# A change to a kernel

A Trainium2 kernel in Tile. Each change is traced through the code before it is run; then its result is given, and at the end why.

## The inputs

From the reference program:

~~~python
D_MODEL = 1024
BATCH = 1
SEQ = 256
DEPTH = 2
GRID_W = 64
CTX_LEN = 256
EPS = 1e-6
N_MOD = 6
ATTN_HEADS = 8
ATTN_KV_HEADS = 2
HEAD_DIM = 64
AXIS_DIM = HEAD_DIM // 2
ROPE_THETA = 10000.0
Q_BLOCK = 128
SSM_HEADS = 8
SSM_HEAD_DIM = 64
SSM_D_INNER = SSM_HEADS * SSM_HEAD_DIM
SSM_GROUPS = 2
SSM_STATE = 64
SSM_CONV_W = 3
SSM_CHUNK = 128
SSM_CONV_DIM = SSM_D_INNER + 2 * SSM_GROUPS * SSM_STATE
Q_DIM = ATTN_HEADS * HEAD_DIM
KV_DIM = ATTN_KV_HEADS * HEAD_DIM
IDX_K = Q_DIM
IDX_V = IDX_K + KV_DIM
IDX_Z = IDX_V + KV_DIM
IDX_XBC = IDX_Z + SSM_D_INNER
IDX_DT = IDX_XBC + SSM_CONV_DIM
IN_PROJ_DIM = IDX_DT + 2 * SSM_HEADS
MIX_OUT_DIM = Q_DIM + SSM_D_INNER
SC_CONV_W = 3
FFN_HIDDEN = -(-(8 * D_MODEL) // (3 * 256)) * 256
N_EVEN = (DEPTH + 1) // 2
N_ODD = DEPTH // 2
DEPTH_2 = 1
HG_HEADS = 4
HG_HEAD_DIM = 128
HG_WIDTH = HG_HEADS * HG_HEAD_DIM
DN_HEADS = 4
DN_HEAD_DIM = 128
DN_WIDTH = DN_HEADS * DN_HEAD_DIM
MIX_WIDTH = HG_WIDTH + DN_WIDTH
HG_CHUNK = 32
def setup_inputs(seed=0):
    out = dict(first_inputs(seed))
    for name, value in second_inputs(seed + 1).items():
        if name != "x":
            out[name + "_2"] = value
    return out
def setup_inputs(seed=0):
    import zlib
    import numpy as np
    out = dict(_drawn_inputs(seed))
    spreads = {}
    factors = {'ctx': 2.712,
     'hy_q_norm': 8.0,
     'hy_k_norm': 8.0,
     'hy_conv_b': 5.29,
     'hy_d_skip': 5.712,
     'hy_ssm_norm': 3.952,
     'ctx_2': 4.111,
     'c_ctx_2': 6.227,
     'norm1_w_2': 8.0,
     'norm2_w_2': 5.552,
     'hg_norm_w_2': 8.0,
     'dn_norm_w_2': 8.0,
     'b_group_2': 8.0,
     'b_expert_2': 53.019,
     'final_norm_w_2': 7.98}
    for name, (base, spread) in spreads.items():
        noise = np.random.default_rng([zlib.crc32(name.encode()), seed]).standard_normal(out[name].shape)
        drawn = base * np.exp(spread * noise) if base else spread * noise
        out[name] = jnp.asarray(drawn.astype(out[name].dtype))
    for name, factor in factors.items():
        out[name] = (out[name] * factor).astype(out[name].dtype)
    return out
~~~

## The kernel

This version passes the check below. Parts that the changes do not touch are left out, as marked.

~~~python
from contextlib import ExitStack
import numpy as np
import concourse.bass as bass
import concourse.tile as tile
from concourse import mybir
from concourse._compat import with_exitstack
F32 = mybir.dt.float32
F32R = mybir.dt.float32r
U32 = mybir.dt.uint32
I32 = mybir.dt.int32
AF = mybir.ActivationFunctionType
ALU = mybir.AluOpType
AX = mybir.AxisListType
PSUM = bass.MemoryType.PSUM
DRAM = bass.MemoryType.DRAM
P = 128
D = 1024
KT = D // P
EPS = 1e-6
_COLS = [
    ("c1", 8), ("c1c", 8), ("c2", 8), ("c2c", 8),
    ("nm0", 8), ("nm1", 8), ("nf0", 8), ("nf1", 8), ("n12", 8), ("n22", 8),
    ("hcw", 18), ("hcb", 6), ("dsk", 4), ("ssn", 4), ("dtw", 128),
    ("scw", 24), ("lb", 8), ("dcw", 108), ("rw", 160), ("abw", 128),
]
_ROWS = [
    ("qn", 64), ("kn", 64), ("dtb", 16), ("alog", 16), ("hgn", 128), ("dnn", 128),
    ("ddtb", 8), ("dalog", 8), ("bge", 20),
# ... lines 29 to 35 stand in the diff
    for n, w in spec:
        out[n] = (o, w)
        o += w
    return out, o
_COFF, _CW = _offsets(_COLS)
_ROFF, _RW = _offsets(_ROWS)
_SOFF, _SW = _offsets(_CST)
_BIG = ["x", "ctx", "ctx_2", "ada_w", "ffn_w_gate", "ffn_w_up", "ffn_w_down", "hy_w_in", "hy_w_out",
        "sc_w_in", "sc_w_out", "w_mod_2", "w_in_2", "w_out_2", "w_gate_2", "w_up_2", "w_down_2"]
_SHAPES = {
    "x": (256, D), "ctx": (256, D), "ctx_2": (256, D), "ada_w": (2, D, 6 * D),
    "ffn_w_gate": (2, D, 2816), "ffn_w_up": (2, D, 2816), "ffn_w_down": (2, 2816, D),
    "hy_w_in": (D, 2064), "hy_w_out": (D, D), "sc_w_in": (D, 3 * D), "sc_w_out": (D, D),
    "w_mod_2": (D, 6 * D), "w_in_2": (D, 4624), "w_out_2": (D, D),
    "w_gate_2": (16, D, 512), "w_up_2": (16, D, 512), "w_down_2": (16, 512, D),
}
def _constants():
    s = np.arange(P)[:, None]
    t = np.arange(P)[None, :]
    c = np.zeros((P, _SW), np.float32)
    def put(name, v):
        o, w = _SOFF[name]
        c[:, o:o + w] = np.asarray(v, np.float32).reshape(P, w)
    put("ident", s == t)
    put("ui", s <= t)
    put("li", s >= t)
    put("us", s < t)
    put("ls", s > t)
    put("ones", np.ones((P, P)))
    tok = np.arange(256, dtype=np.float32)
    row, col = np.floor(tok / 64), tok % 64
    inv = (1.0 / (np.float32(10000.0) ** (np.arange(0, 32, 2, dtype=np.float32) / np.float32(32)))).astype(np.float32)
    ang = np.concatenate([row[:, None] * inv, col[:, None] * inv], axis=-1).astype(np.float32)
    cosd = np.repeat(np.cos(ang), 2, axis=-1).astype(np.float32)
    sind = np.repeat(np.sin(ang), 2, axis=-1).astype(np.float32)
    sind[:, 0::2] *= -1.0
    put("cos", cosd.reshape(2, P, 64).transpose(1, 0, 2))
    put("sin", sind.reshape(2, P, 64).transpose(1, 0, 2))
    sel = np.zeros((P, 4, 32), np.float32)
    for i in range(4):
        sel[i, i, 0:2] = 1.0
    put("sel", sel)
    xm = np.zeros((P, 7, P), np.float32)
# ... lines 79 to 85 stand in the diff
    out = {}
    for n in _BIG:
        out[n] = np.ascontiguousarray(a[n].reshape(_SHAPES[n]))
    def vec(v):
        return v.reshape(-1, P).T
    def mat(w):
        return w.reshape(KT, P, -1).transpose(1, 0, 2).reshape(P, -1)
    cols = {
        "c1": vec(a["c"]), "c1c": vec(a["c_ctx"]), "c2": vec(a["c_2"]), "c2c": vec(a["c_ctx_2"]),
        "nm0": vec(a["norm_mix"][0]), "nm1": vec(a["norm_mix"][1]),
        "nf0": vec(a["norm_ffn"][0]), "nf1": vec(a["norm_ffn"][1]),
        "n12": vec(a["norm1_w_2"]), "n22": vec(a["norm2_w_2"]),
        "hcw": a["hy_conv_w"][0].reshape(3, 6, P).transpose(2, 1, 0).reshape(P, 18),
        "hcb": vec(a["hy_conv_b"]), "dsk": vec(np.repeat(a["hy_d_skip"][0], 64)), "ssn": vec(a["hy_ssm_norm"]),
# ... lines 100 to 103 left out
        "rw": mat(np.concatenate([a["w_group_2"][0], a["w_expert_2"][0]], axis=1)),
        "abw": mat(a["w_in_2"][0][:, 4608:]),
    }
    out["cols"] = np.ascontiguousarray(np.concatenate([cols[n] for n, _ in _COLS], axis=1))
    rows = {
        "qn": a["hy_q_norm"], "kn": a["hy_k_norm"], "dtb": a["hy_dt_bias"], "alog": a["hy_a_log"],
        "hgn": a["hg_norm_w_2"], "dnn": a["dn_norm_w_2"], "ddtb": a["dn_dt_bias_2"], "dalog": a["dn_a_log_2"],
        "bge": np.concatenate([a["b_group_2"].ravel(), a["b_expert_2"].ravel()]),
    }
    out["fn"] = np.ascontiguousarray(np.stack([a["final_norm"], a["final_norm_w_2"]]))
    out["rows"] = np.ascontiguousarray(np.concatenate([rows[n].reshape(1, -1) for n, _ in _ROWS], axis=1))
    out["bias"] = np.ascontiguousarray(
        np.concatenate([a["ada_b"], a["b_mod_2"]], axis=0).reshape(3, 3, 4, 512))
    out["cst"] = _constants()
    return out
@with_exitstack
def tile_model(ctx: ExitStack, tc: tile.TileContext, aps: dict, out: bass.AP, dbg=None):
    nc = tc.nc
    stop = (dbg or {}).get("stop")
    cp = ctx.enter_context(tc.tile_pool(name="cp", bufs=1))
# ... lines 124 to 130 stand in the diff
    nc.sync.dma_start(cols_sb, aps["cols"])
    nc.sync.dma_start(cst, aps["cst"])
    nc.gpsimd.dma_start(rows_sb, aps["rows"].to_broadcast([P, _RW]))
    def col(n):
        o, w = _COFF[n]
        return cols_sb[:, o:o + w]
    def row(n):
        o, w = _ROFF[n]
        return rows_sb[:, o:o + w]
    def cs(n):
        o, w = _SOFF[n]
        return cst[:, o:o + w]
    ident, ones = cs("ident"), cs("ones")
# ... lines 144 to 146 left out
    def banks(**tags):
        pst.close()
        psum["pool"] = pst.enter_context(tc.tile_pool(name="ps" + "".join(tags), bufs=1, space=PSUM))
        psum["tags"] = tags
    banks(A=5, F=2, G=1)
    def bank(name="b", tag=None):
        t = tag or tagsel[0]
        return psum["pool"].tile([P, 512], F32, tag=t, name=name, bufs=psum["tags"][t])
    side = []
    rate = [1]
    def pool(name):
        return tc.tile_pool(name=name, bufs=1, side="right" if tagsel[0] == "F" else "left")
    def pump(n=1):
        for _ in range(n):
            if not side or tagsel[0] != "A":
                return
            tagsel[0] = "F"
            for _ in range(len(side)):
                g = side.pop(0)
                try:
                    r = next(g)
                    side.append(g)
# ... lines 169 to 173 left out
    def drain():
        while side:
            pump()
    def mm(o, l, r, start=True, stop=True):
        nc.tensor.matmul(o, l, r, start=start, stop=stop)
    def mm3(o, l, r, start, stop):
        mm(o, l[0], r[0], start, False)
        mm(o, l[0], r[1], False, False)
        mm(o, l[1], r[0], False, stop)
    def f32(a):
        return a.bitcast(F32)
    cidx = [0]
    def evict(o, i):
        cidx[0] += 1
        if cidx[0] % 2:
            nc.scalar.copy(o, i)
        else:
            nc.vector.tensor_copy(o, i)
    def split_to(hi, lo, src):
        nc.scalar.copy(hi, src)
        nc.vector.tensor_sub(lo, src, f32(hi))
    def raw_tile(src, a, n):
        raw = ring.tile([P, 2048], F32, tag="raw", name="raw", bufs=NRAW)
        v = raw[:, :a * n].rearrange("p (a n) -> p a n", a=a)
        nc.sync.dma_start(v, src)
        return v
    def wsplit(raw, a, n):
        r = 1024 // n
# ... lines 202 to 211 stand in the diff
    def wtile(src, a, n):
        r = wsplit(raw_tile(src, a, n), a, n)
        pump(rate[0])
        return r
    def wsrc(w, k0, nk, c0, n):
        return w[k0 * P:(k0 + nk) * P, c0:c0 + n].rearrange("(a p) n -> p a n", p=P)
    negh = cp.tile([P, 64], F32, name="negh")
    nc.gpsimd.memset(negh, -0.5)
    def rsq(o, i, scale, eps, shape=None):
        nc.gpsimd.tensor_scalar(o, i, scale, eps, op0=ALU.mult, op1=ALU.add)
        n = 1
        for s in o.shape[1:]:
            n *= s
        e = negh[:o.shape[0], :n]
        if len(o.shape) == 3:
            e = e.rearrange("p (a b) -> p a b", a=o.shape[1])
        nc.gpsimd.tensor_tensor(o, o, e, op=ALU.pow)
    states = ctx.enter_context(ExitStack())
    stp = states.enter_context(tc.tile_pool(name="states", bufs=1, side="right"))
    S = [stp.tile([P, 2, 4, P], F32, name=n) for n in ("Shg", "Sdn")]
    gvs = ctx.enter_context(ExitStack())
    gvp = gvs.enter_context(tc.tile_pool(name="gv", bufs=1, side="right"))
    csil = {}
    for s, (a, b) in (("1", ("c1", "c1c")), ("2", ("c2", "c2c"))):
        t = gvp.tile([P, KT, 32], F32, name="csil" + s)
        nc.gpsimd.memset(t, 0.0)
        nc.scalar.activation(t[:, :, 0], col(a), AF.Silu)
        nc.scalar.activation(t[:, :, 1], col(b), AF.Silu)
        csil[s] = t
    MATS = [(aps["ada_w"][0], "1"), (aps["ada_w"][1], "1"), (aps["w_mod_2"], "2")]
    def run(g):
        try:
            while True:
# ... lines 245 to 247 left out
    def gemv(m, s):
# ... lines 249 to 251 left out
        nc.gpsimd.dma_start(bs, aps["bias"][m, s])
        for kt in range(KT):
            raw = ring.tile([P, 2048], F32, tag="raw", name="raw", bufs=NRAW)
            nc.sync.dma_start(raw, w[kt * P:(kt + 1) * P, s * 2048:(s + 1) * 2048])
            for g in range(4):
                mm(o[32 * g:32 * g + 32, :], csil[cn][:, kt, :], raw[:, g * 512:(g + 1) * 512], kt == 0, False)
            yield
        for g in range(4):
            mm(o[32 * g:32 * g + 32, :], cs("sel")[:4, g * 32:(g + 1) * 32], bs, False, True)
        r = gvp.tile([P, 512], F32, tag="gvr", name="gvr", bufs=1)
        nc.scalar.copy(r, o)
        return r
    def gv_cols(r, nr, name):
        t = bank()
        for j in range(4):
            nc.tensor.transpose(t[:, j * P:(j + 1) * P], r[:, j * P:(j + 1) * P], ident)
        v = t.rearrange("p (j g r) -> p r g j", j=4, g=4)
        outs = []
        for i in range(nr):
            c = cp.tile([P, 4, 4], F32, name=f"{name}_{i}")
            nc.vector.tensor_copy(c, v[:, i])
            outs.append(c.rearrange("p g j -> p (g j)"))
# ... lines 274 to 282 left out
    MOD = {}
    def need(k):
        while k not in MOD:
# ... lines 286 to 298 left out
    def acol(sc, nw, name):
        a = cp.tile([P, 8], F32, name=name)
        nc.vector.scalar_tensor_tensor(a, sc, 1.0, nw, op0=ALU.add, op1=ALU.mult)
        return a
# ... lines 303 to 319 left out
    def norm_steps(a, sh, hi, lo, src=None, xsplit=None):
        with pool("nrm") as np_:
            if src is None:
                xs, rs = X, rstd_x()
            else:
                xs = []
# ... lines 326 to 334 left out
            for b in range(2):
                dg.append(np_.tile([P, P], F32, name=f"dg{b}"))
# ... lines 337 to 354 left out
    X = [cp.tile([P, D], F32, name=f"x{b}") for b in range(2)]
# ... lines 356 to 363 left out
    def out_proj(w, lh, ll, gd, first=None):
        with tc.tile_pool(name="op", bufs=1) as op:
            g = bc_row(gd, op)
            for n in range(2):
                o = [bank() for _ in range(2)]
                for k0 in (0, 4):
                    wt = first(n) if first is not None and k0 == 0 else wtile(wsrc(w, k0, 4, n * 512, 512), 4, 512)
# ... lines 371 to 377 left out
        if dbg is not None and name in dbg:
            nc.gpsimd.dma_start(dbg[name], ap)
    def hybrid(begin):
        w = aps["hy_w_in"]
        with ExitStack() as stack:
# ... lines 383 to 387 left out
            with tc.tile_pool(name="nrm0", bufs=1) as np_:
# ... lines 389 to 415 left out
            hs = proj.enter_context(tc.tile_pool(name="hys", bufs=1))
# ... lines 417 to 421 left out
                t = hs.tile([P, 512], F32, tag="rp", name="cv", bufs=3)
# ... lines 423 to 439 left out
            for f0, nf in ((4, 2), (0, 4)):
                o = [bank() for _ in range(nf)]
                nk = 4 if nf == 4 else 8
                for k0 in range(0, KT, nk):
                    wt = wtile(wsrc(w, k0, nk, 1280 + f0 * P, nf * P), nk, nf * P)
# ... lines 445 to 456 left out
                    nc.gpsimd.tensor_mul(rope_c[:, i, b, :], cs("cos")[:, b * 64:(b + 1) * 64], g)
# ... lines 458 to 465 left out
                t = hs.tile([P, 512], F32, tag="rp", name="rp", bufs=3)
# ... lines 467 to 474 left out
            wt = wtile(wsrc(w, 0, 8, 512, 256), 8, 256)
# ... lines 476 to 481 left out
            for b in range(4):
# ... lines 483 to 485 left out
                sq = hs.tile([P, 512], F32, tag="rp", name="sq", bufs=3)[:, :P].rearrange("p (h d) -> p h d", h=2)
# ... lines 487 to 493 left out
                k2 = hs.tile([P, 2, 2, 64], F32, tag="k2", name="k2", bufs=2)
# ... lines 495 to 508 left out
            for k0 in (0, 4):
                wt = wtile(wsrc(w, k0, 4, 0, 512), 4, 512)
# ... lines 511 to 517 left out
                sq = hs.tile([P, 8, 64], F32, tag="rp", name="sq", bufs=3)
# ... lines 519 to 533 left out
            for k0 in (0, 4):
                wt = wtile(wsrc(w, k0, 4, 768, 512), 4, 512)
# ... lines 536 to 548 left out
            at = stack.enter_context(tc.tile_pool(name="at", bufs=1))
# ... lines 550 to 607 left out
            def first(n):
                raw = ring.tile([P, 2048], F32, tag="raw", name="raw", bufs=NRAW)
# ... lines 610 to 616 left out
    def ssd(hp, xbc, dtT, gy):
# ... lines 618 to 692 left out
        for j in range(4):
            G = {}
            for dr in range(2):
# ... lines 696 to 710 left out
                last = (127, 128)[dr]
# ... lines 712 to 741 left out
        nc.scalar.activation(t, t, AF.Exp, scale=-1.0)
        nc.scalar.activation(t, t, AF.Ln, bias=1.0)
        nc.vector.scalar_tensor_tensor(o, x, 0.0, t, op0=ALU.max, op1=ALU.add)
    def ffn(i, a, sh):
        wg, wu, wd = aps["ffn_w_gate"][i], aps["ffn_w_up"][i], aps["ffn_w_down"][i]
        with tc.tile_pool(name=f"ff{i}", bufs=1) as fp:
# ... lines 748 to 750 left out
            with tc.tile_pool(name=f"fg{i}", bufs=1) as gp:
                ac = [gp.tile([P, D], F32, name=f"ac{b}") for b in range(2)]
                g2 = bc_row(need(f"g2_{i}"), gp)
                chunks = [(c * 512, 512) for c in range(5)] + [(2560, 256)]
                prev = None
                def down(c0, n, th, tl, last):
                    for nh in range(2):
                        o = [bank("do") for _ in range(2)]
                        wt = wtile(wsrc(wd, c0 // P, n // P, nh * 512, 512), n // P, 512)
                        for k in range(n // P):
                            for b in range(2):
                                mm3(o[b], (th[:, k, b * P:(b + 1) * P], tl[:, k, b * P:(b + 1) * P]),
                                    wt[k], k == 0, k == n // P - 1)
                        for b in range(2):
                            v = ac[b][:, nh * 512:(nh + 1) * 512]
                            x = X[b][:, nh * 512:(nh + 1) * 512]
                            if last:
                                residual(b, nh, o[b], g2, gp)
                            elif c0 == 0:
                                nc.scalar.copy(v, o[b])
                            else:
                                nc.vector.tensor_add(v, v, o[b])
                                if c0 == chunks[-2][0]:
                                    nc.vector.tensor_mul(v, v, g2[:, nh * 512:(nh + 1) * 512])
                                    nc.vector.tensor_add(x, x, v)
                for ci, (c0, n) in enumerate(chunks):
                    sl = []
                    for w in (wg, wu):
                        o = [bank("gu") for _ in range(2)]
                        nk = 4 if n == 512 else 8
                        for k0 in range(0, KT, nk):
                            wt = wtile(wsrc(w, k0, nk, c0, n), nk, n)
                            for k in range(nk):
                                for b in range(2):
                                    mm3(o[b][:, :n],
                                        (hi[:, k0 + k, b * P:(b + 1) * P], lo[:, k0 + k, b * P:(b + 1) * P]),
                                        wt[k], k0 + k == 0, k0 + k == KT - 1)
                        for b in range(2):
                            if w is wg:
                                t = gp.tile([P, 512], F32, tag=f"sl{b}", name="sl", bufs=1)
                                nc.scalar.activation(t[:, :n], o[b][:, :n], AF.Silu)
                                sl.append(t)
                            else:
                                nc.vector.tensor_mul(sl[b][:, :n], sl[b][:, :n], o[b][:, :n])
                    if prev is not None:
                        down(*prev, False)
                    th = gp.tile([P, 4, 256], F32R, tag="th", name="th", bufs=2)
                    tl = gp.tile([P, 4, 256], F32R, tag="tl", name="tl", bufs=2)
                    for b in range(2):
                        t = bank("tt")
                        for j in range(n // P):
                            nc.tensor.transpose(t[:, j * P:(j + 1) * P], sl[b][:, j * P:(j + 1) * P], ident)
                        tv = t[:, :n].rearrange("p (j t) -> p j t", t=P)
                        split_to(th[:, :n // P, b * P:(b + 1) * P], tl[:, :n // P, b * P:(b + 1) * P], tv)
                    prev = (c0, n, th, tl)
                down(*prev, True)
    def shortconv(a, sh, g1):
        w = aps["sc_w_in"]
        cw = col("scw").rearrange("p (f j) -> p f j", f=8)
        with tc.tile_pool(name="sc", bufs=1) as sc:
# ... lines 811 to 814 left out
            norm_mod(a, sh, hi, lo)
            for fg in range(4):
                o = []
                for i in (1, 2, 0):
                    wt = wtile(wsrc(w, 0, KT, i * D + fg * 256, 256), KT, 256)
                    q = bank()
                    for k in range(KT):
                        for f in range(2):
                            mm3(q[:, f * 256:(f + 1) * 256],
                                (wt[k][0][:, f * P:(f + 1) * P], wt[k][1][:, f * P:(f + 1) * P]),
                                (hi[:, k, :], lo[:, k, :]), k == 0 and f == 0, k == KT - 1 and f == 1)
                    o.append(q)
# ... lines 827 to 829 left out
                nc.scalar.copy(pf, o[0])
                nc.vector.tensor_mul(pf, pf, o[1])
                for f in range(2):
                    c = cw[:, fg * 2 + f, :]
                    nc.scalar.activation(y[:, f, :], p[:, f, :], AF.Copy, scale=c[:, 1:2])
                    nc.vector.scalar_tensor_tensor(y[:, f, 1:], p[:, f, :255], c[:, 0:1], y[:, f, 1:],
                                                   op0=ALU.mult, op1=ALU.add)
                    nc.vector.scalar_tensor_tensor(y[:, f, :255], p[:, f, 1:], c[:, 2:3], y[:, f, :255],
                                                   op0=ALU.mult, op1=ALU.add)
                yf = y.rearrange("p f t -> p (f t)")
# ... lines 840 to 849 stand in the diff
                if i == 0:
                    for n in range(2):
                        jk = fp.tile([P, 512], F32, tag="jk", name="jk", bufs=2)
                        square_sum(SSQ[:, b, n:n + 1], X[b][:, n * 512:(n + 1) * 512], jk)
    def proj_tok(w, c0, hi, lo):
        o = [bank() for _ in range(2)]
        for k0 in (0, 4):
            wt = wtile(wsrc(w, k0, 4, c0, 512), 4, 512)
            for k in range(4):
                for b in range(2):
                    mm3(o[b], (hi[:, k0 + k, b * P:(b + 1) * P], lo[:, k0 + k, b * P:(b + 1) * P]), wt[k],
                        k0 + k == 0, k0 + k == KT - 1)
            yield
        return o
    def proj_T(w, c0, hi, lo):
        o = [bank() for _ in range(2)]
        for k0 in (0, 4):
            wt = wtile(wsrc(w, k0, 4, c0, 512), 4, 512)
            for k in range(4):
                for f in range(4):
                    mm3(o[f // 2][:, (f % 2) * 256:(f % 2 + 1) * 256],
                        (wt[k][0][:, f * P:(f + 1) * P], wt[k][1][:, f * P:(f + 1) * P]),
                        (hi[:, k0 + k, :], lo[:, k0 + k, :]),
                        k0 + k == 0 and f % 2 == 0, k0 + k == KT - 1 and f % 2 == 1)
            yield
        return [q.rearrange("p (f t) -> p f t", f=2) for q in o]
    def log_forget(f, lf, kf):
        nc.scalar.activation(lf, f, AF.Abs)
        nc.scalar.activation(lf, lf, AF.Exp, scale=-1.0)
        nc.scalar.activation(lf, lf, AF.Ln, bias=1.0)
        nc.vector.scalar_tensor_tensor(kf, f, 0.0, lf, op0=ALU.max, op1=ALU.add)
        nc.vector.scalar_tensor_tensor(lf, f, 0.0, lf, op0=ALU.min, op1=ALU.subtract)
        nc.scalar.activation(kf, kf, AF.Exp, scale=-1.0)
    def flat(t):
        return t.rearrange("p a b -> p (a b)")
    def hg_ctx(hi, lo, S):
        w = aps["w_in_2"]
        with pool("hgc") as hp:
            v = [hp.tile([P, 512], F32, name=f"v{b}") for b in range(2)]
            o = yield from proj_tok(w, 512, hi, lo)
            for b in range(2):
                nc.scalar.copy(v[b], o[b])
            for dr in range(2):
# ... lines 893 to 898 left out
                for b in range(2):
                    o = bank()
                    cross = b == dr
                    mm(o, cs(("ls", "us")[dr]), lf[b], True, not cross)
# ... lines 903 to 913 left out
                nc.scalar.copy(S[:, dr].rearrange("p h e -> p (h e)"), o)
                yield
    def hg_tiles(hp):
        def big(n):
            return hp.tile([P, 4, 256], F32, name=n)
        A, U = [[big(f"{n}{d}") for d in range(2)] for n in "AU"]
# ... lines 920 to 922 left out
    def hg_raw(hi, lo, raw, i):
        U, q = raw[1:3]
# ... lines 925 to 931 left out
    def hg_gates(raw, hp, bufs):
        A, U = raw[:2]
        for fn, kw in ((AF.Abs, {}), (AF.Exp, dict(scale=-1.0)), (AF.Ln, dict(bias=1.0))):
# ... lines 935 to 955 left out
    def hg_core(A, U, q, v, g, S, mh, ml, res):
        with tc.tile_pool(name="hgl", bufs=1) as hp:
# ... lines 958 to 970 left out
            kk, k2 = big("kk"), big("qq")
# ... lines 972 to 976 left out
            for lv in range(8):
# ... lines 978 to 997 left out
                sh = list(abe.shape)
# ... lines 999 to 1037 left out
    def dn_conv(i, hi, lo, lat, res, dp, hp, bufs):
        cw = col("dcw").rearrange("p (f j) -> p f j", f=12)
        po = yield from proj_T(aps["w_in_2"], 2560 + 512 * i, hi, lo)
        raw = []
        for o in po:
            raw.append(hp.tile([P, 2, 256], F32, tag="scr", name="raw", bufs=bufs))
            evict(raw[-1], o)
        def taps():
            r = dp.tile([P, 4, 256], F32, tag="q" if i == 0 else "big", name=f"qkv{i}", bufs=1 if i == 0 else 2)
            for j, o in enumerate(raw):
                for f in range(2):
# ... lines 1049 to 1053 left out
                    ov = o[:, f, :].rearrange("p (r c) -> p r c", r=n)
                    ncl = 256 // n
                    for a in range(3):
                        for b in range(3):
# ... lines 1058 to 1061 left out
                            c0, c1 = max(0, -dc), ncl - max(0, dc)
# ... lines 1063 to 1085 left out
    def dn_core(res, S, lat, dp, both):
# ... lines 1087 to 1089 left out
        with pool("dn") as hp:
# ... lines 1091 to 1100 left out
            be = hp.tile([P, 2, 8], F32, name="be")
# ... lines 1102 to 1123 left out
            Y, AT, WT, A, Q = {}, {}, {}, {}, {}
# ... lines 1125 to 1169 left out
            def join(cs_, lv):
                m = 1 << lv
                gs = [(c, dr) for c in cs_ for dr in range(2)]
# ... lines 1173 to 1200 left out
            def weights(c):
                wt = dp.tile([P, 8, P], F32, tag="big", name="wT", bufs=2)
# ... lines 1203 to 1337 left out
    def mixer2(Shg, Sdn, a, sh):
        w = aps["w_in_2"]
        with tc.tile_pool(name="m2", bufs=1) as mp, tc.tile_pool(name="m2d", bufs=1, side="right") as dp:
# ... lines 1341 to 1345 left out
            with tc.tile_pool(name="hgr", bufs=1) as rp:
                hv = rp
                NS = 2
                raw = hg_tiles(rp)
                taps = run(dn_conv(1, hi, lo, True, res, dp, hv, NS))
                dn_gates(hi, lo, res, dp, hv)
                dn = dn_core(res, Sdn, True, dp, True)
# ... lines 1353 to 1357 left out
                gates = hg_gates(raw, hv, NS)
# ... lines 1359 to 1362 left out
                side.append(hg_core(*raw, Shg, hi, lo, res))
                qt = run(dn_conv(0, hi, lo, True, res, dp, hv, NS))
                side.append(qt)
                run(hg_rest(hi, lo, raw, 0))
                run(qt)
                vt = run(dn_conv(2, hi, lo, True, res, dp, hv, NS))
                side.append(vt)
                run(hg_rest(hi, lo, raw, 1))
                po = run(proj_tok(w, 4096, hi, lo))
                for b, o in enumerate(po):
                    nc.scalar.activation(flat(zg[b]), o, AF.Silu)
                    nc.gpsimd.tensor_mul(zg[b], zg[b], row("dnn").unsqueeze(1).to_broadcast([P, 4, P]))
# ... lines 1375 to 1379 left out
            out_proj(aps["w_out_2"], hi, lo, MOD["g1_2"])
    def route(lg, rp):
        def small(n, name):
            return rp.tile([P, 2, n], F32, name=name)
        def b4(v):
            return v.to_broadcast([P, 2, 4])
        iota4 = cs("iota")[:, :4].unsqueeze(1).to_broadcast([P, 2, 4])
        def first_max(v, name):
            m, oh, c, i = small(1, name + "m"), small(4, name + "o"), small(4, name + "c"), small(1, name + "i")
            nc.vector.tensor_reduce(m[:, :, 0], v, axis=AX.X, op=ALU.max)
            nc.vector.tensor_tensor(oh, v, b4(m), op=ALU.is_equal)
            nc.vector.scalar_tensor_tensor(c, oh, -1024.0, iota4, op0=ALU.mult, op1=ALU.add)
            nc.vector.tensor_reduce(i[:, :, 0], c, axis=AX.X, op=ALU.min)
            nc.vector.tensor_tensor(oh, c, b4(i), op=ALU.is_equal)
            return m, oh
        g = lg[:, :, 0:4]
        gm, G = first_max(g, "g")
        ex = small(4, "gex")
        nc.vector.tensor_sub(ex, g, b4(gm))
        nc.scalar.activation(ex, ex, AF.Exp)
        gw = small(1, "gw")
        nc.vector.tensor_reduce(gw[:, :, 0], ex, axis=AX.X, op=ALU.add)
        nc.vector.reciprocal(gw, gw)
        e4 = small(4, "e4")
        tm = rp.tile([P, 2, 4, 4], F32, name="tm")
        for b in range(2):
            nc.vector.tensor_mul(tm[:, b], lg[:, b, 4:].rearrange("p (g j) -> p j g", g=4),
                                 G[:, b, :].unsqueeze(1).to_broadcast([P, 4, 4]))
        nc.vector.tensor_reduce(e4, tm, axis=AX.X, op=ALU.add)
        m1, O1 = first_max(e4, "a")
        e5 = small(4, "e5")
        nc.vector.scalar_tensor_tensor(e5, O1, -1e30, e4, op0=ALU.mult, op1=ALU.add)
# ... lines 1412 to 1415 left out
        nc.vector.tensor_scalar(w1, d, 1.0, None, op0=ALU.add)
        nc.vector.reciprocal(w1, w1)
        nc.vector.tensor_mul(w1, w1, gw)
        nc.vector.tensor_mul(d, d, w1)
        sj, gj, t4 = small(4, "sj"), small(4, "gj"), small(4, "t4")
        nc.vector.tensor_add(sj, O1, O2)
        nc.vector.tensor_mul(gj, O1, b4(w1))
        nc.vector.tensor_mul(t4, O2, b4(d))
        nc.vector.tensor_add(gj, gj, t4)
        sel, gate = small(16, "sel"), small(16, "gate")
        for b in range(2):
            gb = G[:, b, :].unsqueeze(2).to_broadcast([P, 4, 4])
            for o, i in ((sel, sj), (gate, gj)):
# ... lines 1429 to 1440 stand in the diff
                norm_mod(a, sh, hi, lo, xsplit=xs)
                wh = rp.tile([P, KT * 20], F32R, name="rwh")
                wl = rp.tile([P, KT * 20], F32R, name="rwl")
                split_to(wh, wl, col("rw"))
                o = bank("lgT")
                for k in range(KT):
                    mm3(o[:20, :256], (wh[:, k * 20:(k + 1) * 20], wl[:, k * 20:(k + 1) * 20]),
                        (hi[:, k, :], lo[:, k, :]), k == 0, k == KT - 1)
                lT = rp.tile([20, 256], F32, name="lT")
                nc.scalar.copy(lT, o[:20, :256])
                t = bank()
                for b in range(2):
                    nc.tensor.transpose(t[:, b * 20:(b + 1) * 20], lT[:, b * P:(b + 1) * P], ident[:20, :20])
                lg = rp.tile([P, 2, 20], F32, name="lg")
# ... lines 1455 to 1461 stand in the diff
                mm(o[:, 16:32], cs("us"), sel[:, 1, :], True, False)
# ... lines 1463 to 1494 stand in the diff
                        k = 2 * k2 + j
# ... lines 1496 to 1561 stand in the diff
    def stopped(s):
        if stop != s:
            return False
        drain()
        for b in range(2):
            nc.sync.dma_start(out[b * P:(b + 1) * P, :], X[b])
        return True
    def gemvs():
        yield from mods(0, (1, 2))
        if stop != "hy":
            yield from mods(2, (0,))
            yield from mods(1, (0, 1, 2))
            yield from mods(2, (1, 2))
    def context(S):
        while "c1_2" not in MOD:
            yield "idle"
        c = MOD["c1_2"][1]
        yield from mixer2_ctx(*S, acol(c[:, 8:16], col("n12"), "a2c"), c[:, 0:8])
    def begin():
        side.append(gemvs())
        if stop not in ("hy", "ffn0", "sc", "ffn1", "fn1"):
            side.append(context(S))
# ... lines 1584 to 1587 left out
    ffn(0, acol(need("sc2_0"), col("nf0"), "af0"), MOD["sh2_0"])
# ... lines 1589 to 1592 left out
    shortconv(acol(c[:, 8:16], col("nm1"), "a1"), c[:, 0:8], need("g1_1"))
    if stopped("sc"):
        return
    ffn(1, acol(need("sc2_1"), col("nf1"), "af1"), need("sh2_1"))
    if stopped("ffn1"):
        return
    drain()
    gvs.close()
    banks(A=4, F=2, H=2)
    final(0)
    if stopped("fn1"):
        return
    c = MOD["c1_2"][0]
    mixer2(*S, acol(c[:, 8:16], col("n12"), "a2l"), c[:, 0:8])
    if stopped("mx2"):
# ... lines 1608 to 1615 stand in the diff
    args = {n: nc.dram_tensor(f"in_{n}_dram", a.shape, F32, kind="ExternalInput").ap() for n, a in packed.items()}
    o = nc.dram_tensor("out_0_dram", (256, D), F32, kind="ExternalOutput").ap()
    with tile.TileContext(nc, schedule_with_timeline_sim=True) as tc:
        tile_model(tc, args, o, dbg)
def kernel(**inputs):
    import concourse.bacc as _bacc
    from concourse.bass_utils import run_bass_kernel_spmd as _run
    packed = _pack(inputs)
    nc = _bacc.Bacc("TRN2", target_bir_lowering=False, num_devices=1)
    _build(nc, packed)
    r = _run(nc, [{f"in_{n}_dram": a for n, a in packed.items()}], core_ids=[0])
    return r.results[0]["out_0_dram"].reshape(1, 256, D)
~~~

## The check

Each version is built for the chip and then run in the instruction-level simulator with its race detector on. The run must end, and the outputs must be finite and agree with the reference within bounds. A version can fail by a data race, a semaphore race, a deadlock, NaN or inf, wrong values, a read of memory that it has not written, or a refusal by the build. The simulator fills memory that was never written with NaN and refuses most reads of bytes that still belong to an earlier tile. Tile gives a tile its slot at its first write; tiles of one tag take their slots in the order in which the code first writes them, while other ready work may be reordered; a deadlock over slots is found when the kernel is built.

## Change 1, to the kernel above

~~~diff
--- before.py
+++ after.py
@@ -29,7 +29,7 @@
 ]
 _CST = [
     ("ident", 128), ("ui", 128), ("li", 128), ("us", 128), ("ls", 128), ("ones", 128),
-    ("cos", 128), ("sin", 128), ("sel", 128), ("xm", 896), ("iota", 128),
+    ("cos", 128), ("sin", 128), ("sel", 128), ("xm", 896), ("iota", 64), ("pow2", 16),
 ]
 def _offsets(spec):
     o, out = 0, {}
@@ -79,7 +79,8 @@
     for i in range(7):
         xm[:, i, :] = ((s ^ t) >> i) == 1
     put("xm", xm)
-    put("iota", np.broadcast_to(t, (P, P)))
+    put("iota", np.broadcast_to(t[:, :64], (P, 64)))
+    put("pow2", np.broadcast_to(2.0 ** np.arange(16)[None, :], (P, 16)))
     return c
 def _pack(inputs):
     a = {k: np.asarray(v) for k, v in inputs.items()}
@@ -124,7 +125,7 @@
     ring = ctx.enter_context(tc.tile_pool(name="ring", bufs=1))
     sp = ctx.enter_context(tc.tile_pool(name="sp", bufs=2))
     dram = ctx.enter_context(tc.tile_pool(name="dram", bufs=1, space=DRAM))
-    NRAW, NHL = 3, 3
+    NRAW, NHL, NMW, NAHEAD = 3, 3, 9, 9
     cols_sb = cp.tile([P, _CW], F32, name="cols_sb")
     rows_sb = cp.tile([P, _RW], F32, name="rows_sb")
     cst = cp.tile([P, _SW], F32, name="cst")
@@ -202,10 +203,8 @@
         out = []
         for k0 in range(0, a, r):
             m = min(r, a - k0)
-            hi = ring.tile([P, 1024], F32R, tag="whi", name="whi", bufs=NHL)
-            lo = ring.tile([P, 1024], F32R, tag="wlo", name="wlo", bufs=NHL)
-            hi = hi[:, :m * n].rearrange("p (a n) -> p a n", a=m)
-            lo = lo[:, :m * n].rearrange("p (a n) -> p a n", a=m)
+            hl = ring.tile([P, 2, 1024], F32R, tag="whl", name="whl", bufs=NHL)
+            hi, lo = [hl[:, i, :m * n].rearrange("p (a n) -> p a n", a=m) for i in range(2)]
             split_to(hi, lo, raw[:, k0:k0 + m, :])
             out += [(hi[:, k, :], lo[:, k, :]) for k in range(m)]
         return out
@@ -840,10 +839,11 @@
                 nc.vector.tensor_mul(yf, yf, o[2])
                 split_to(mh[:, fg * 2:fg * 2 + 2, :], ml[:, fg * 2:fg * 2 + 2, :], y)
             out_proj(aps["sc_w_out"], mh, ml, g1)
-    def final(i):
+    def final(i, w=None):
         with tc.tile_pool(name=f"fn{i}", bufs=1) as fp:
-            w = fp.tile([P, D], F32, name="fnw")
-            nc.gpsimd.dma_start(w, aps["fn"][i:i + 1, :].to_broadcast([P, D]))
+            if w is None:
+                w = fp.tile([P, D], F32, name="fnw")
+                nc.gpsimd.dma_start(w, aps["fn"][i:i + 1, :].to_broadcast([P, D]))
             rs = rstd_x()
             for b in range(2):
                 nc.vector.scalar_tensor_tensor(X[b], X[b], rs[:, b:b + 1], w, op0=ALU.mult, op1=ALU.mult)
@@ -1429,12 +1429,15 @@
                 nc.vector.tensor_mul(o[:, b, :].rearrange("p (g j) -> p g j", g=4), gb,
                                      i[:, b, :].unsqueeze(1).to_broadcast([P, 4, 4]))
         return sel, gate
-    def moe(a, sh, gd):
+    def moe(a, sh, gd, wload):
         with tc.tile_pool(name="moe", bufs=1) as mp:
             g2 = bc_row(gd, mp)
+            fw = mp.tile([P, D], F32, name="fnw1")
+            nc.gpsimd.dma_start(fw, aps["fn"][1:2, :].to_broadcast([P, D]))
             xs = [(mp.tile([P, D], F32R, name=f"xh{b}"), mp.tile([P, D], F32R, name=f"xl{b}")) for b in range(2)]
-            pos = [mp.tile([P, 2, 16], F32, name=f"pos{i}") for i in range(2)]
-            cnt = mp.tile([P, 1], I32, name="cnt")
+            pos = mp.tile([P, 2, 16], F32, name="pos")
+            gate = mp.tile([P, 2, 16], F32, name="gates")
+            over = mp.tile([P, 3], I32, name="over")
             with tc.tile_pool(name="rt", bufs=1) as rp:
                 hi = rp.tile([P, KT, 256], F32R, name="r_hi")
                 lo = rp.tile([P, KT, 256], F32R, name="r_lo")
@@ -1455,7 +1458,6 @@
                 nc.vector.tensor_add(lg, t[:, :40].rearrange("p (b n) -> p b n", b=2),
                                      row("bge").unsqueeze(1).to_broadcast([P, 2, 20]))
                 sel, gate_ = route(lg, rp)
-                gate = mp.tile([P, 2, 16], F32, name="gates")
                 nc.vector.tensor_copy(gate, gate_)
                 o = bank("pos")
                 mm(o[:, 0:16], cs("us"), sel[:, 0, :])
@@ -1463,32 +1465,58 @@
                 mm(o[:, 16:32], ones, sel[:, 0, :], False, True)
                 mm(o[:, 32:48], ones, sel[:, 0, :], True, False)
                 mm(o[:, 32:48], ones, sel[:, 1, :], False, True)
-                nc.vector.scalar_tensor_tensor(pos[0], o[:, :32].rearrange("p (b e) -> p b e", b=2), 1.0, sel,
+                nc.vector.scalar_tensor_tensor(pos, o[:, :32].rearrange("p (b e) -> p b e", b=2), 1.0, sel,
                                                op0=ALU.add, op1=ALU.mult)
-                nc.vector.tensor_scalar(pos[0], pos[0], -1.0, None, op0=ALU.add)
-                nc.vector.tensor_scalar(pos[1], pos[0], -float(P), None, op0=ALU.add)
-                cm = rp.tile([P, 1], F32, name="cm")
-                nc.vector.tensor_reduce(cm, o[:, 32:48], axis=AX.X, op=ALU.max)
-                nc.vector.tensor_copy(cnt, cm)
-            experts(0, xs, pos[0], gate, a, sh, g2)
-            n = nc.values_load(cnt[0:1, 0:1], min_val=0, max_val=256)
-            with tc.If(n > P):
-                experts(1, xs, pos[1], gate, a, sh, g2)
-    def experts(p, xs, pos, gate, a, sh, g2):
-        with tc.tile_pool(name=f"ex{p}", bufs=1) as mp:
-            wg, wu, wd = aps["w_gate_2"], aps["w_up_2"], aps["w_down_2"]
+                nc.vector.tensor_scalar(pos, pos, -1.0, None, op0=ALU.add)
+                ov = rp.tile([P, 3, 16], F32, name="ov")
+                for i in range(3):
+                    nc.vector.scalar_tensor_tensor(ov[:, i, :], o[:, 32:48], 64.0 * (i + 1), cs("pow2"),
+                                                   op0=ALU.is_gt, op1=ALU.mult)
+                of = rp.tile([P, 3], F32, name="of")
+                nc.vector.tensor_reduce(of, ov, axis=AX.X, op=ALU.add)
+                nc.vector.tensor_copy(over, of)
+            experts(xs, pos, gate, over, a, sh, g2, wload)
+            final(1, fw)
+    def wloader(wp):
+        srcs = []
+        for e in range(16):
+            for w in ("w_gate_2", "w_up_2"):
+                srcs += [wsrc(aps[w][e], k0, 4, 0, 512) for k0 in (0, 4)]
+            srcs += [aps["w_down_2"][e][r * 256:(r + 1) * 256, :].rearrange("(a p) n -> p a n", p=P) for r in range(2)]
+        queue = []
+        cnt = [0]
+        def ahead(n):
+            while len(queue) < n and cnt[0] < len(srcs):
+                i = cnt[0] % (NMW + NRAW + NHL)
+                if i < NMW:
+                    t = wp.tile([P, 2048], F32, tag="mw", name="mw", bufs=NMW)
+                elif i < NMW + NHL:
+                    t = ring.tile([P, 2048], F32, tag="whl", name="mwl", bufs=NHL)
+                else:
+                    t = ring.tile([P, 2048], F32, tag="raw", name="mwr", bufs=NRAW)
+                src = srcs[cnt[0]]
+                v = t.rearrange("p (a n) -> p a n", a=src.shape[1])
+                nc.sync.dma_start(v, src)
+                queue.append(v)
+                cnt[0] += 1
+        def take(n):
+            ahead(n)
+            out = queue[:n]
+            del queue[:n]
+            return out
+        return take, ahead
+    def experts(xs, pos, gate, over, a, sh, g2, wload):
+        take, ahead = wload
+        with tc.tile_pool(name="ex", bufs=1) as mp:
             out_ = [[bank("cmb") for _ in range(2)] for _ in range(2)]
-            prev = None
-            def gather(pr):
-                ohs = []
-                for b in range(2):
-                    oh = mp.tile([P, 2, P], F32R, tag=f"oh{b}", name="oh", bufs=2)
-                    for i in range(2):
-                        e = 2 * pr + i
-                        nc.vector.tensor_scalar(oh[:, i, :], cs("iota"), pos[:, b, e:e + 1], None, op0=ALU.is_equal)
-                    ohs.append(oh)
-                xh = mp.tile([P, KT, 256], F32R, tag="xgh", name="xgh", bufs=2)
-                xl = mp.tile([P, KT, 256], F32R, tag="xgl", name="xgl", bufs=2)
+            words = [nc.values_load(over[0:1, i:i + 1], min_val=0, max_val=65535) for i in range(3)]
+            iota = cs("iota")
+            oh = mp.tile([P, 2, 16, 64], F32R, name="oh")
+            for b in range(2):
+                nc.vector.tensor_tensor(oh[:, b], iota.unsqueeze(1).to_broadcast([P, 16, 64]),
+                                        pos[:, b, :].unsqueeze(2).to_broadcast([P, 16, 64]), op=ALU.is_equal)
+            def gather(q):
+                xg = mp.tile([P, KT, 256], F32, tag="xg", name="xg", bufs=2)
                 for k2 in range(KT // 2):
                     t = bank("ga", "F")
                     for j in range(2):
@@ -1496,66 +1524,100 @@
                         for b in range(2):
                             for u in range(2):
                                 mm(t[:, j * 256:(j + 1) * 256], xs[b][u][:, k * P:(k + 1) * P],
-                                   ohs[b].rearrange("p e s -> p (e s)"), (b, u) == (0, 0), (b, u) == (1, 1))
-                    h = mp.tile([P, 2, 256], F32, tag="xgf", name="xgf", bufs=2)
+                                   oh[:, b, 4 * q:4 * q + 4, :].rearrange("p e s -> p (e s)"),
+                                   (b, u) == (0, 0), (b, u) == (1, 1))
                     for j in range(2):
                         k = 2 * k2 + j
-                        nc.vector.tensor_scalar(h[:, j, :], t[:, j * 256:(j + 1) * 256], a[:, k:k + 1], sh[:, k:k + 1],
-                                                op0=ALU.mult, op1=ALU.add)
-                    split_to(xh[:, 2 * k2:2 * k2 + 2, :], xl[:, 2 * k2:2 * k2 + 2, :], h)
+                        affine(xg[:, k, :], t[:, j * 256:(j + 1) * 256], k)
+                return xg
+            def affine(o, i, k):
+                if k % 2:
+                    nc.scalar.activation(o, i, AF.Identity, scale=a[:, k:k + 1], bias=sh[:, k:k + 1])
+                else:
+                    nc.vector.tensor_scalar(o, i, a[:, k:k + 1], sh[:, k:k + 1], op0=ALU.mult, op1=ALU.add)
+            def places(e, ohe):
                 t = bank("ohT", "F")
+                for b in range(2):
+                    for h in range(2):
+                        mm(t[64 * h:64 * h + 64, b * P:(b + 1) * P], f32(ohe[b]), ident)
+                for b in range(2):
+                    for h in range(2):
+                        mm(t[64 * h:64 * h + 64, 256:257], f32(ohe[b]), gate[:, b, e:e + 1], b == 0, b == 1)
+                ohT = mp.tile([P, 256], F32R, tag="ohT", name="ohT", bufs=2)
+                nc.scalar.copy(ohT, t[:, :256])
+                gs = mp.tile([P, 1], F32, tag="gs", name="gs", bufs=2)
+                nc.vector.tensor_copy(gs, t[:, 256:257])
+                return ohT, gs
+            def hidden(x, w):
+                o = bank("gu", "U")
                 for i in range(2):
+                    for k in range(KT):
+                        r = w[2 * i + k // 4][:, k % 4, :]
+                        for h in range(2):
+                            mm(o[64 * h:64 * h + 64, i * 256:(i + 1) * 256], x[:, k, :], r[:, h * 256:(h + 1) * 256],
+                               k == 0, k == KT - 1)
+                sl = mp.tile([P, 256], F32, tag="sl", name="sl", bufs=2)
+                nc.scalar.activation(sl, o[:, :256], AF.Silu)
+                nc.vector.tensor_mul(sl, sl, o[:, 256:])
+                return sl
+            def down(sl, w, gs):
+                t = bank("aT", "F")
+                for j in range(2):
+                    nc.tensor.transpose(t[:, j * P:(j + 1) * P], sl[:, j * P:(j + 1) * P], ident)
+                aT = mp.tile([P, 256], F32, tag="aT", name="aT", bufs=2)
+                nc.scalar.copy(aT, t[:, :256])
+                o = bank("dn", "U")
+                for k in range(4):
+                    c0 = (k % 2) * P + (k // 2) * 64
+                    for n in range(2):
+                        mm(o[64 * n:64 * n + 64, :], aT[:, c0:c0 + 64], w[4 + k // 2][:, k % 2, n * 512:(n + 1) * 512],
+                           k == 0, k == 3)
+                yh = mp.tile([P, 512], F32R, tag="yh", name="yh", bufs=1)
+                yl = mp.tile([P, 512], F32R, tag="yl", name="yl", bufs=1)
+                nc.scalar.activation(yh, o, AF.Copy, scale=gs)
+                nc.vector.scalar_tensor_tensor(yl, o, gs, f32(yh), op0=ALU.mult, op1=ALU.subtract)
+                return yh, yl
+            def combine(ohT, ys, first, last):
+                for b in range(2):
+                    for u, y in enumerate(ys):
+                        for n in range(2):
+                            r = slice(64 * n, 64 * n + 64)
+                            mm(out_[b][n], ohT[r, b * P:(b + 1) * P], y[r, :], first and u == 0, last and u == 1)
+            def more(e, w, p):
+                o1 = mp.tile([P, 2, 64], F32R, tag="o1", name="o1", bufs=1)
+                for b in range(2):
+                    nc.vector.tensor_scalar(o1[:, b, :], iota, 64.0 * p, pos[:, b, e:e + 1], op0=ALU.add,
+                                            op1=ALU.is_equal)
+                x = mp.tile([P, KT, 64], F32, tag="x1", name="x1", bufs=1)
+                t = bank("g1", "F")
+                for k in range(KT):
                     for b in range(2):
-                        nc.tensor.transpose(t[:, (2 * i + b) * P:(2 * i + b + 1) * P], f32(ohs[b][:, i, :]), ident)
-                ohT = mp.tile([P, 2, 256], F32R, tag="ohT", name="ohT", bufs=2)
-                nc.scalar.copy(ohT.rearrange("p e t -> p (e t)"), t)
-                t = bank("gs", "F")
-                for i in range(2):
-                    for b in range(2):
-                        mm(t[:, i:i + 1], f32(ohs[b][:, i, :]), gate[:, b, 2 * pr + i:2 * pr + i + 1], b == 0, b == 1)
-                gs = mp.tile([P, 2], F32, tag="gs", name="gs", bufs=2)
-                nc.vector.tensor_copy(gs, t[:, :2])
-                return xh, xl, ohT, gs
-            def down(e, th, tl, ohT, gs):
-                i = e % 2
-                for nh in range(2):
-                    wt = wtile(wsrc(wd[e], 0, 4, nh * 512, 512), 4, 512)
-                    o = bank("dn", "F")
-                    for k in range(4):
-                        mm3(o, (th[:, k, :], tl[:, k, :]), wt[k], k == 0, k == 3)
-                    yh = mp.tile([P, 512], F32R, tag="yh", name="yh", bufs=2)
-                    yl = mp.tile([P, 512], F32R, tag="yl", name="yl", bufs=2)
-                    nc.scalar.activation(yh, o, AF.Copy, scale=gs[:, i:i + 1])
-                    nc.vector.scalar_tensor_tensor(yl, o, gs[:, i:i + 1], f32(yh), op0=ALU.mult, op1=ALU.subtract)
-                    for b in range(2):
-                        mm(out_[b][nh], ohT[:, i, b * P:(b + 1) * P], yh, e == 0, False)
-                        mm(out_[b][nh], ohT[:, i, b * P:(b + 1) * P], yl, False, e == 15)
+                        for u in range(2):
+                            mm(t[:, k * 64:(k + 1) * 64], f32(xs[b][u][:, k * P:(k + 1) * P]), f32(o1[:, b, :]),
+                               (b, u) == (0, 0), (b, u) == (1, 1))
+                for k in range(KT):
+                    affine(x[:, k, :], t[:, k * 64:(k + 1) * 64], k)
+                ohT, gs = places(e, [o1[:, b, :] for b in range(2)])
+                combine(ohT, down(hidden(x, w), w, gs), False, False)
+            prev = None
+            xg = gather(0)
             for e in range(16):
-                if e % 2 == 0:
-                    xh, xl, ohT, gs = gather(e // 2)
-                i = e % 2
-                sl = mp.tile([P, 512], F32, tag="sl", name="sl", bufs=2)
-                for w in (wg, wu):
-                    o = bank("gu", "U")
-                    for k0 in (0, 4):
-                        wt = wtile(wsrc(w[e], k0, 4, 0, 512), 4, 512)
-                        for k in range(4):
-                            mm3(o, (xh[:, k0 + k, i * P:(i + 1) * P], xl[:, k0 + k, i * P:(i + 1) * P]), wt[k],
-                                k0 + k == 0, k0 + k == KT - 1)
-                    if w is wg:
-                        nc.scalar.activation(sl, o, AF.Silu)
-                    else:
-                        nc.vector.tensor_mul(sl, sl, o)
-                t = bank("aT", "F")
-                for k in range(4):
-                    nc.tensor.transpose(t[:, k * P:(k + 1) * P], sl[:, k * P:(k + 1) * P], ident)
-                th = mp.tile([P, 4, P], F32R, tag="th", name="th", bufs=2)
-                tl = mp.tile([P, 4, P], F32R, tag="tl", name="tl", bufs=2)
-                split_to(th, tl, t.rearrange("p (k t) -> p k t", k=4))
+                ahead(NAHEAD)
+                w = take(6)
+                ohT, gs = places(e, [oh[:, b, e, :] for b in range(2)])
+                sl = hidden(xg[:, :, 64 * (e % 4):64 * (e % 4) + 64], w)
+                if e % 4 == 3 and e < 15:
+                    xg = gather(e // 4 + 1)
                 if prev is not None:
-                    down(*prev)
-                prev = (e, th, tl, ohT, gs)
-            down(*prev)
+                    combine(*prev, e == 1, False)
+                prev = ohT, down(sl, w, gs)
+                with tc.If((words[0] & (1 << e)) > 0):
+                    more(e, w, 1)
+                    with tc.If((words[1] & (1 << e)) > 0):
+                        more(e, w, 2)
+                        with tc.If((words[2] & (1 << e)) > 0):
+                            more(e, w, 3)
+            combine(*prev, False, True)
             for nh in range(2):
                 for b in range(2):
                     residual(b, nh, out_[b][nh], g2, mp)
@@ -1608,8 +1670,10 @@
         return
     states.close()
     banks(A=4, U=2, F=2)
-    moe(acol(MOD["sc2_2"], col("n22"), "a2m"), MOD["sh2_2"], MOD["g2_2"])
-    final(1)
+    with tc.tile_pool(name="mw", bufs=1, side="right") as wp:
+        wload = wloader(wp)
+        wload[1](NMW)
+        moe(acol(MOD["sc2_2"], col("n22"), "a2m"), MOD["sh2_2"], MOD["g2_2"], wload)
     for b in range(2):
         nc.sync.dma_start(out[b * P:(b + 1) * P, :], X[b])
 def _build(nc, packed, dbg=None):
~~~

### Trace

1. The hunks, in order.
- `_CST`: `iota` narrows from 128 to 64 columns; `pow2` adds 16.
- `_constants`: fills both.
- Constants line: `NMW, NAHEAD = 9, 9`.
- `wsplit`: tags `whi` and `wlo` become one tag `whl`, [P, 2, 1024], 3 slots.
- `final(i, w=None)`: accepts a preloaded weight row.
- `moe`: new `fw`; `pos` is one tile; `gate` is allocated earlier; `over` [P, 3] I32 replaces `cnt`.
- Overflow words: built from `o[:, 32:48]` and `pow2`.
- `wloader`: DMA weights through `mw` (9), `whl` (3) and `raw` (3).
- `experts`: 64-slot blocks, `oh`, `xg`, `places`, `hidden`, `down`, `combine`, `more`. `yh` and `yl` fall from `bufs=2` to `bufs=1`. Up to three nested `tc.If` blocks per expert.
- Tail: pool `mw` on the right side, 9 early loads, `moe` called with `wload`.

2. Constants. `_SW` goes from 2176 to 2128 columns. `iota` is read as `[:, :4]` in `route` and at full 64 in `experts`. `put` reshapes to (P, 64) and (P, 16), which match. `pow2` is written by the existing `cst` DMA. This closes.

3. `whl` in `wsplit`: r = 1024 // n, so m * n is at most 1024 and `hl[:, i, :m * n]` fits. One tile holds both halves, 8 KiB a slot; two tags of 4 KiB x 3 become one of 8 KiB x 3. Same 24 KiB.

4. Overflow words. Does each operand suit VectorE? `o[:, 32:48]` is PSUM and `cs("pow2")` is SBUF, so there is one PSUM tensor input. Each column holds the expert's token count, equal on every partition because `ones` is the stationary operand. The sum of distinct powers up to 2^15 is at most 65535, exact in fp32, and `max_val=65535` allows it. Word i says count > 64(i+1). Counts up to 256 need blocks 0 to 3, and `more` with p = 1, 2, 3 covers them. The nested order is right because the words are monotone. This closes.

5. Weight ring. The cycle is 15 tiles.
- Before `moe`: indices 0..8 into `mw`.
- e=0: `ahead(9)` adds none; `take(6)` gives 0..5, leaving 6..8.
- e=1: adds 9..14 (`whl` 9..11, `raw` 12..14); takes 6..11.
- e=2: adds 15..20 into `mw` slots of 0..5, which e=0 used; takes 12..17.
- General e: newest index 6e+8 replaces 6e-7, owned by e-2, finished.
- End: 96 sources; e=15 takes 90..95.
No weight slot waits on a later reader. This closes.

6. Weight shapes. Gate and up pieces have a=4, n=512. Down pieces are 256 rows by 1024, a=2, n=1024. Both fill 2048 columns. `hidden` reads `w[0..3]`, `down` reads `w[4]` and `w[5]`. In `hidden`, the output at partitions 64h holds hidden columns h*256 onward. After the transposes, `aT` column j*128 + 64h + token holds hidden h*256 + j*128 + p. Chunk k needs h = k // 2, j = k % 2, and `c0 = (k % 2) * P + (k // 2) * 64` gives it. Correct.

7. PSUM groups. In `hidden` and `down`, interleaved groups lie on partitions 0-63 and 64-127, which are different quadrants; the Trainium skill's PSUM page makes `first_mm` clear only the written quadrants of the bank. Groups sharing quadrants run one after another. In `combine`, K=64 at rows 64n writes `out_[b][n]`, so the two row tiles target different banks, always the same row tile per bank. No collision between row tiles.

8. `combine` start flag. The main block of expert 0 is combined at e=1 with `first` true. But `more(0, w, 1)`, if taken, issues at e=0, before that, with `first` False. Trace: at e=0 `more` adds expert 0's second block into `out_`; at e=1 the flag `first and u == 0` clears the bits and overwrites the bank. Expert 0's overflow contribution is lost when expert 0 has more than 64 tokens, and that first matmul also runs without `first_mm` onto unreset bits. A fault, conditional on the data and only met if the kernel runs.

9. Does `yh` with one slot survive the loop without overflow blocks? e=0: `down` writes yh0. e=1: `combine(*prev, ...)` reads yh0, then `down` writes yh1. The reader is before the next writer, so the plain path closes.

10. Does it survive with the `If` bodies traced? The bodies are built whatever the runtime words are. Order at e=0:
- `prev = ohT, down(sl, w, gs)` writes yh0 and yl0; their reader is not yet traced.
- `with tc.If(...)`: `more(0, w, 1)` calls `down(hidden(x, w), w, gs)`, which executes `mp.tile([P, 512], F32R, tag="yh", ..., bufs=1)` and writes yh0'.
- At e=1, after the block: `combine(*prev, e == 1, False)` reads yh0 and yl0.
The tag `yh` has one slot. The first write of yh0' needs yh0 released, and yh0 is released only after its last accessor, the combine at e=1.

11. Could the scheduler hoist that combine ahead of the `If`? The body of `more` ends in `combine(...)`, which writes `out_[b][n]` for all four banks. The later combine writes the same banks, so it is ordered behind the body by a write-after-write dependence. The `If` is also scheduled as one unit, so the later combine cannot slip in halfway. The cycle is: body's yh0' write -> release of yh0 -> combine at e=1 -> body's combine -> body's yh0' write. The same holds for `yl`. It closes on every schedule.

12. Other tags in that nest. `ohT` and `gs` have 2 slots: ohT0 stays live, the overflow block takes the other, and block 2 reuses it after block 1's combine. `o1` and `x1` have one slot each but their readers finish inside each `more`. `sl` and `aT` are read at once. `xg` has two slots; `gather` for the next group runs after `hidden` of e%4 == 3. Only `yh` and `yl` carry a value across the `If`.

13. Space. The expert pool holds, among others, `oh` 8, `xg` 16, `ohT` 2, `sl` 2, `aT` 2, `yh` and `yl` 4, `x1` 2, `o1` 0.5 KiB; outside it are 24 KiB of `g2`, `fw`, `xs`, 72 KiB of `mw` and 48 KiB of ring. The remaining long-lived tiles are partly in omitted lines, so the total cannot be formed; it looks tight.

14. Weighing. The slot cycle through `yh`/`yl` is certain, starts at expert 0, and is met when the kernel is built. The `first` flag of step 8 would matter only in a kernel that runs with an overfull expert 0. A space refusal remains possible but not shown. The forecast is a deadlock over the single `yh` slot.

Verdict before the run: it deadlocks (chance of passing: 4 in 100).

### Result

The version deadlocked.

~~~text
DeadlockException: Deadlock detected!
Tile mw_11144 (needed by I-11145, InstDMACopy from kernel.py::1499) is waiting for a slot of tag 'mw' (without tag= or offset=, a tile's tag is its name) of pool 'mw' (bufs=9); all of that tag's slots are held by mw_9878, mw_9880, mw_9882, mw_9884, mw_9886, mw_9888, mw_9890, mw_9892, mw_9894.
Tile mwr_12149 (needed by I-12150, InstDMACopy from kernel.py::1499) is waiting for a slot of tag 'raw' of pool 'ring' (bufs=3); all of that tag's slots are held by mwr_10670, mwr_10672, mwr_10674.
Tile mwl_11630 (needed by I-11631, InstDMACopy from kernel.py::1499) is waiting for a slot of tag 'whl' of pool 'ring' (bufs=3); all of that tag's slots are held by mwl_10664, mwl_10666, mwl_10668.
Tile ohT_10336 (needed by I-10271, BassTileConditionalBlock from kernel.py::1614) is waiting for a slot of tag 'ohT' (without tag= or offset=, a tile's tag is its name) of pool 'ex' (bufs=2); only 1 of that tag's slots is held (by ohT_10213), but this control-flow block can't start until as many are free as its body uses.
If the tiles on a line above must be live at the same time, raise bufs= for their tag or give some of them another tag.
  line 1689, in kernel: _build(nc, packed)
  line 1682, in _build: with tile.TileContext(nc, schedule_with_timeline_sim=True) as tc:
~~~

## Trying a fix

The block line says that tag 'ohT' has 2 slots, 1 held by ohT_10213, and that I-10271, the `tc.If` at line 1614, needs more free than remain. Its nested body makes three `ohT` tiles through `more`, so likely reserves both slots. The held tile sits in `prev`; its reader, `combine(*prev, e == 1, False)`, comes after the block and writes the same banks. Step 12 wrongly cleared `ohT`; steps 10 and 11 hold for `yh`, `yl`, and `gs` is alike. The 'mw', 'raw' and 'whl' lines are loads queued behind the blocked experts. The added `If` after `prev` set it off. A repair must leave nothing live in `prev` there, which costs no space, unlike extra tags. Step 8's start flag is the same misordering and needs mending too.

~~~diff
--- before.py
+++ after.py
@@ -1600,16 +1600,5 @@
                 ohT, gs = places(e, [o1[:, b, :] for b in range(2)])
                 combine(ohT, down(hidden(x, w), w, gs), False, False)
-            prev = None
-            xg = gather(0)
-            for e in range(16):
-                ahead(NAHEAD)
-                w = take(6)
-                ohT, gs = places(e, [oh[:, b, e, :] for b in range(2)])
-                sl = hidden(xg[:, :, 64 * (e % 4):64 * (e % 4) + 64], w)
-                if e % 4 == 3 and e < 15:
-                    xg = gather(e // 4 + 1)
-                if prev is not None:
-                    combine(*prev, e == 1, False)
-                prev = ohT, down(sl, w, gs)
+            def overflow(e, w):
                 with tc.If((words[0] & (1 << e)) > 0):
                     more(e, w, 1)
@@ -1618,5 +1607,17 @@
                         with tc.If((words[2] & (1 << e)) > 0):
                             more(e, w, 3)
-            combine(*prev, False, True)
+            xg = gather(0)
+            for e in range(16):
+                ahead(NAHEAD)
+                w = take(6)
+                if e == 15:
+                    overflow(e, w)
+                ohT, gs = places(e, [oh[:, b, e, :] for b in range(2)])
+                sl = hidden(xg[:, :, 64 * (e % 4):64 * (e % 4) + 64], w)
+                if e % 4 == 3 and e < 15:
+                    xg = gather(e // 4 + 1)
+                combine(ohT, down(sl, w, gs), e == 0, e == 15)
+                if e < 15:
+                    overflow(e, w)
             for nh in range(2):
                 for b in range(2):
~~~

Each `combine` now precedes the next `If`, so `ohT`, `gs`, `yh` and `yl` can all be free when a block starts. Expert 0 opens the four banks before its overflow adds to them. Expert 15 runs its overflow first, so the main combine closes them. No tile or byte is added. What remains is hidden behind the deadlock: the register tests on `words`, and the numerics of the 64-slot path. These hold the odds down. Chance of passing: 66 in 100.

The patched version passed the check.

The pass confirms that the build orders with nothing in `prev` across a block, and that space suffices. The patch cures the fault: each `combine` is now written right after its own `down`, and no longer after the next expert's `hidden`. "`gs` is alike" is false: `down` reads it before the `If`. "must leave nothing live" is too strong: separate tags would free the slots too. The start-flag mend was not tested alone, and the result does not show whether expert 0 had more than 64 tokens, so the pass does not prove that mend. The patched version was not run on a chip.

## Why change 1 failed

By the message, this control-flow block starts only when as many slots of tag `ohT` are free as its body uses. By the code, the reader of the carried tile follows the body in program order and writes the same `out_` banks, so it cannot release the slot first. Before the change, the single `tc.If` stood after all of `experts(0, ...)`, and its body drew its `ohT`, `yh` and `yl` tiles from a pool of its own, `ex1`.

On a chip. The build stops while the instructions are being ordered, so no program exists and nothing reaches a chip.

The trace in hindsight. Steps 10 and 11 decided it: a value in `prev` crosses the `If` while the body draws on its tags. The cycle traced was `yh`/`yl`; the message prints `ohT`.

Step 12 is false twice. "the overflow block takes the other, and block 2 reuses it": the message refuses the block with 1 of 2 slots held. "Only `yh` and `yl` carry a value across the `If`": `prev` also holds `ohT`, so three tiles whose tags the body draws on do. `xg` and weights loaded ahead cross it as well, but the body makes no tile of their tags.

Step 8's fault, the `first` flag clearing expert 0's overflow sum, never ran, since the build stopped first. The patched version lacks it: expert 0's main `combine` comes before its overflow. The space doubt of step 13 is settled: the patched version keeps every tile's size and slot count, and it built.

To carry over. When a `tc.If` body is put between a tile's write and its last read, list every tile carried across it and count, per tag, the slots the body uses for the tiles it makes, nested blocks included: by the message they must be free at once before the block starts.
